# A change to a kernel

A Trainium2 kernel in raw Bass. Each change is traced through the code before it is run; then its result is given, and at the end why.

## The inputs

From the reference program:

~~~python
D_MODEL = 1024
BATCH = 1
SEQ = 256
DEPTH = 1
MEM_LEN = 256
HEAD_DIM = 64
N_HEADS = D_MODEL // HEAD_DIM
N_KV_GROUPS = 4
HEADS_PER_GROUP = N_HEADS // N_KV_GROUPS
CMP_BLOCK = 32
CMP_STRIDE = 16
SEL_BLOCK = 64
SEL_TOP_N = 16
WINDOW = 512
Q_BLOCK = 128
SEL_Q_CHUNK = 16
CONV_CH = D_MODEL
CONV_WIDTH = 31
X_HEADS = 4
X_HEAD_DIM = D_MODEL // X_HEADS
D_FF = int(math.ceil(8 * D_MODEL / 3 / 256)) * 256
REL_BUCKETS = 32
REL_MAX_DIST = 128
EPS = 1e-6
SPLIT_SIZES = (
    2 * CONV_CH,
    N_HEADS * HEAD_DIM,
    N_KV_GROUPS * HEAD_DIM,
    N_KV_GROUPS * HEAD_DIM,
    N_KV_GROUPS * HEAD_DIM,
    N_KV_GROUPS * HEAD_DIM,
    N_KV_GROUPS * HEAD_DIM,
    N_KV_GROUPS * HEAD_DIM,
    3 * N_HEADS,
    D_MODEL,
    D_MODEL,
)
N_IN = sum(SPLIT_SIZES)
SPLIT_POINTS = tuple(int(v) for v in np.cumsum(SPLIT_SIZES)[:-1])
D_MIX = D_MODEL
D_A = D_MIX // 2
D_B = D_MIX - D_A
A_GROUPS = 8
A_GROUP_DIM = D_A // A_GROUPS
CHUNK = 128
B_HEADS = 8
N_KEYS = 128
def setup_inputs(seed=0):
    out = dict(first_inputs(seed))
    for name, value in second_inputs(seed + 1).items():
        if name != "x":
            out[name + "_2"] = value
    return out
def setup_inputs(seed=0):
    import zlib
    import numpy as np
    out = dict(_drawn_inputs(seed))
    spreads = {}
    factors = {'norm_mix_g': 3.104,
     'conv_ln_g': 2.726,
     'norm_x_g': 6.649,
     'ln_v_g_2': 10.55,
     'ln_v_b_2': 9.861,
     'b_spatial_2': 10.412,
     'out_norm_a_g_2': 10.774,
     'out_norm_b_g_2': 10.305,
     'norm2_g_2': 9.936,
     'final_norm_g_2': 8.178,
     'conv_dw_b': 3.234,
     'conv_ln_b': 4.726,
     'norm_ffn_g': 4.305}
    for name, (base, spread) in spreads.items():
        noise = np.random.default_rng([zlib.crc32(name.encode()), seed]).standard_normal(out[name].shape)
        drawn = base * np.exp(spread * noise) if base else spread * noise
        out[name] = __import__('jax').numpy.asarray(drawn.astype(out[name].dtype))
    for name, factor in factors.items():
        out[name] = (out[name] * factor).astype(out[name].dtype)
    return out
~~~

## The kernel

This version passes the check below. Parts that the changes do not touch are left out, as marked.

~~~python
from contextlib import ExitStack
import math
import numpy as np
import concourse.bass as bass
from concourse import mybir
F32 = mybir.dt.float32
F32R = mybir.dt.float32r
U32 = mybir.dt.uint32
ALU = mybir.AluOpType
ACT = mybir.ActivationFunctionType
AX = mybir.AxisListType.X
P = 128
S = 256
TT = S // P
SHIFTS = 16
D = 1024
KC = D // P
RING = 4
EPS = 1e-6
NEG = -1e30
MAX_FLOOR = -1e29
G, R, HD = 4, 4, 64
NH = G * R
CONV_W = 31
CMP_BLOCK, CMP_STRIDE = 32, 16
NCMP = (S - CMP_BLOCK) // CMP_STRIDE + 1
XH, XHD = 4, 256
FC = 22
H2, HD2 = 8, 64
PH, TOPK, NK = 8, 16, 128
NEXP = 128
EARLY = NEXP // 2
TB = 4
# ... lines 34 to 40 stand in the diff
GATE_UNITS = 16 - len(HEADS_ALONE)
PWOUT = [(0, 0), (0, 1), (0, 2), (1, 0), (0, 3), (1, 1), (0, 4), (1, 2), (0, 5), (1, 3), (0, 6), (1, 4), (0, 7), (1, 5), (1, 6), (1, 7)]
for _name, _n in STAGES:
    FIRST[_name] = UNITS
    UNITS += _n
(G_MIX, G_X, G_FFN, G_FINAL, G_NORM1, G_NORM2, CONV_B, CONV_LNG, CONV_LNB, G_OUT2, G_BOTH) = range(11)
def build(nc, stream, xT_d, memT_d, cols_d, dw_d, onehot_d, relb_d, pos_d, w1_d, w2_d, ident_d, iota_d,
          lnv_d, rope_d, wsT_d, bs_d, lc_d, skT_d, fg_d, out_d):
    ctx = ExitStack()
    with ctx:
        def sb(name, shape, dt=F32):
            return ctx.enter_context(nc.sbuf_tensor(name, shape, dt))
        def sem(name):
            return ctx.enter_context(nc.semaphore(name))
# ... lines 55 to 57 left out
        a_hi = sb("operand_hi", [P, KC, S], F32R)
        a_lo = sb("operand_lo", [P, KC, S], F32R)
# ... lines 60 to 62 left out
        ident = sb("ident", [P, P])
        ones = sb("ones_mean", [P, P])
        std = sb("std", [P, S])
# ... lines 66 to 68 left out
        eps = sb("eps", [P, 1])
        mx = sb("row_max", [P, 2, 6])
        sums = sb("row_sum", [P, 2, 6])
        rinv = sb("row_scale", [P, 2, 6])
        def at(offset, *dims):
            n = int(np.prod(dims))
            v = arena[:, offset:offset + n]
            if len(dims) == 2:
                v = v.rearrange("p (a b) -> p a b", a=dims[0])
            elif len(dims) == 3:
                v = v.rearrange("p (a b c) -> p a b c", a=dims[0], b=dims[1])
            elif len(dims) == 4:
                v = v.rearrange("p (a b c d) -> p a b c d", a=dims[0], b=dims[1], c=dims[2])
            return v
        xT = at(0, KC, S)
# ... lines 84 to 91 left out
        bias = at(17408, NH, 384)
# ... lines 93 to 106 left out
        cols = at(32568, 11, KC)
# ... lines 108 to 116 left out
        ua, va = at(6144, TT, 512), at(7168, TT, 512)
        q2, k2, v2 = (at(8192 + 1024 * n, TT, 512) for n in range(3))
        wsT = at(11264, 8, P)
        lnv = at(12288, 2, 512)
        rope = at(13312, TT, 2, 32)
        bs = at(13440, 8)
        stat = at(13448, 32)
        qk2T = at(13824, 2, 4, S)
        lc = at(15872, TT, S)
        mix = at(16384, 2, TT, 512)
# ... lines 127 to 133 stand in the diff
        sc = at(20480, TT, 2 * PH, NK)
        cand = at(20480, TT * PH, TOPK, TOPK)
        rest = at(24576, 256)
# ... lines 137 to 155 left out
        bank = [ctx.enter_context(nc.psum_tensor(f"bank{b}", [P, 512], F32)) for b in range(8)]
        bias_d = nc.dram_tensor("bias_rows", [NH, SHIFTS, 512], F32, kind="Internal")
# ... lines 158 to 160 left out
        unit_done = sem("unit_done")
        bank_free = [sem(f"bank_free{b}") for b in range(8)]
        act_seq, dve_seq, pool_seq = sem("act_seq"), sem("dve_seq"), sem("pool_seq")
        consts_in, const2_in, lnv_in = sem("consts_in"), sem("const2_in"), sem("lnv_in")
# ... lines 165 to 169 left out
        col_sum = sem("col_sum")
# ... lines 171 to 175 left out
        opnd_hi = sem("opnd_hi")
# ... lines 177 to 214 left out
        stat_ready = sem("stat_ready")
        stat_std = sem("stat_std")
        ln2 = sem("ln2")
        mixed = sem("mixed")
        roped = sem("roped")
        qk_t = sem("qk_t")
        s2 = sem("s2")
        s2_biased = sem("s2_biased")
        s2_exp = sem("s2_exp")
        p2t = sem("p2t")
# ... lines 225 to 230 stand in the diff
        c_exp = sem("c_exp")
        c_sub = sem("c_sub")
        tile_act = sem("tile_act")
# ... lines 234 to 242 left out
        U = FIRST
        (O_MEM, O_MIX, O_CONV, O_Y, O_X, O_XO, O_FFN, O_2, O_MIX2, O_PEER, O_EXP) = range(11)
# ... lines 245 to 247 left out
        (N_MIX, N_X, N_FFN, N_2, N_PEER) = range(5)
        SQUARED = [1 + KC * (k - 1) for k in range(6)]
        uses, filled, base = [0] * 8, {}, {}
# ... lines 251 to 254 left out
        def emptied(eng, name):
            b, n = filled[name]
            eng.wait_ge(bank_free[b], n)
        block = ctx.enter_context(nc.Block())
        @block.sync
        def _(sp):
# ... lines 261 to 278 left out
        def _(pe):
            def take(b, name=None):
                if uses[b]:
                    pe.wait_ge(bank_free[b], uses[b])
                uses[b] += 1
                if name is not None:
                    filled[name] = (b, uses[b])
            def drained(*banks):
                for b in banks:
                    pe.wait_ge(bank_free[b], uses[b])
# ... lines 289 to 296 left out
            def project_cols(u, b, name=None, first=None):
                s = u % RING
                unit(u)
                take(b, name)
                for c in range(KC):
                    c0 = slice(c * P, (c + 1) * P)
                    if first is not None:
                        chunk_ready(first, c)
                    m = three(bank[b][:, 0:S], w_hi[:, s, c0], w_lo[:, s, c0], a_hi[:, c, :], a_lo[:, c, :],
                              c == 0, c == KC - 1)
                m.then_inc(unit_done, 1)
            def project_rows(u0, b, name, first=None):
                for t in range(TT):
                    take(b + t, (name, t))
                for j in range(4):
                    row_unit(u0, j, b, first)
# ... lines 313 to 327 left out
            def operand(k):
                if k in FROM_PSUM:
                    drained(4, 5, 6, 7)
                else:
                    pe.wait_ge(opnd_ready, READY[k])
            def norm(k, b=3):
                take(b, ("norm", k))
                for c in range(KC):
                    pe.wait_ge(norm_sq, SQUARED[k] + c + 1 if k else 1)
                    m = pe.matmul(bank[b][:, 0:S], ones[:], sq[:, c, :], start=c == 0, stop=c == KC - 1)
                m.then_inc(norm_sum, 1)
            def norm_cols(k, b):
                take(b, ("cols", k))
                for c in range(KC):
                    pe.wait_ge(norm_sq, SQUARED[k] + c + 1)
                    for t in range(TT):
                        m = pe.matmul(bank[b][:, 2 * t:2 * t + 2], sq[:, c, t * P:(t + 1) * P], mean2[:, c, :],
                                      start=c == 0 and t == 0, stop=c == KC - 1, skip_group_check=True)
                m.then_inc(col_sum, 1)
# ... lines 347 to 455 left out
            def rows_out(u, n, xh, xl, name, landed_bank):
                unit(u)
                if n == 0:
                    for b in range(4):
                        take(b, (name, b))
                for c in range(KC):
                    c0 = slice(c * P, (c + 1) * P)
                    m = three(bank[c // 2][:, (c % 2) * S:(c % 2 + 1) * S], w_hi[:, u % RING, c0], w_lo[:, u % RING, c0],
                              xh, xl, n == 0 and c % 2 == 0, n == KC - 1, skip_group_check=True)
                    if n == KC - 1 and c in (1, 3, 5):
                        m.then_inc(landed_bank, 1)
                m.then_inc(unit_done, 1)
# ... lines 468 to 536 left out
            def ffn_up(u, slot, b, free, first=None):
# ... lines 538 to 546 left out
                m.then_inc(unit_done, 1)
            def ffn_down(u, slot, f, par, first=False, last=False):
                pe.wait_ge(lo_ready, u + 1)
                pe.wait_ge(hid_ready, f + 1)
                for c in range(KC):
# ... lines 552 to 557 stand in the diff
                    b = 4 + 2 * ((k + 1) % 2)
                    for n in range(2):
                        had = uses[b + n] + (1 if (k + 1) % 2 == 0 else 0) + k // 2
                        ffn_up(i * 12 + (u0 + 2 + 3 * k + n), (u0 + 2 + 3 * k + n) % RING, b + n, i * 2 + had)
                    ffn_down(i * 12 + (u0 + 4 + 3 * k), (u0 + 4 + 3 * k) % RING, i * 4 + k, k % 2, first and k == 0)
# ... lines 563 to 572 left out
            f = FC - 1
            u = u0 + 2 + 3 * (f - 1)
            for n in range(2):
                ffn_up(u + n, (u + n) % RING, 6 + n, uses[6 + n] + f // 2)
            for b in (4, 5, 6, 7):
# ... lines 578 to 588 stand in the diff
                    take(6 + half, ("qk", n, half))
                    for j in range(2):
                        c = 2 * half + j
                        for t in range(TT):
                            src = (q2, k2)[n][:, t, c * P:(c + 1) * P]
# ... lines 594 to 660 stand in the diff
                take(b, ("sk", hp))
                for t in range(TT):
                    m = pe.matmul(bank[b][:, t * NK:(t + 1) * NK], qq[:, hp, t * P:(t + 1) * P], skT[:, hp % 2, :],
                                  start=True, stop=True)
# ... lines 665 to 673 stand in the diff
                        for half in range(2):
                            b = 2 * t + half
                            take(b)
                            for j in range(4):
                                pe.matmul(bank[b][:, j * P:(j + 1) * P], xT[:, 4 * half + j, t * P:(t + 1) * P], ident[:],
                                          start=j == 0, stop=False, skip_group_check=True)
            subkey_scores(2 * PH - 1)
            def expert_up(u, slot, b, free, first=None):
# ... lines 682 to 689 left out
                m.then_inc(unit_done, 1)
# ... lines 691 to 826 left out
        def _(act):
# ... lines 828 to 833 left out
            def hi_to(n):
                for u in range(rounded[0], min(n, UNITS)):
                    hi(u, u % RING)
                rounded[0] = max(rounded[0], n)
            def after(ins):
                ins.then_inc(act_seq, 1)
                seq[0] += 1
                act.wait_ge(act_seq, seq[0])
# ... lines 842 to 853 left out
            def norm(k, b=3):
                act.wait_ge(norm_sum, k + 1)
                act.activation(std[:], bank[b][:, 0:S], ACT.Sqrt, bias=eps[:, 0:1]).then_inc(bank_free[b], 1)
            def squares(c):
                act.activation(sq[:, c, :], xT[:, c, :], ACT.Square).then_inc(norm_sq, 1)
            def residual_squares(name):
                for j in range(KC):
                    hi_to(U[name] + j + RING)
                    emptied(act, (name, j))
                    squares(j)
            def scaled_operand(k, gain):
                operand(k, lambda c: xT[:, c, :], lambda c: None, scale=lambda c: cols[:, gain, c:c + 1])
            def operand(k, source, ready, first=0, scale=None):
                hi_to(FIRST_USE[k] + RING - 1)
                act.wait_ge(unit_done, FIRST_USE[k]) if FIRST_USE[k] else None
                for c in range(KC):
                    ready(c)
                    act.activation(a_hi[:, c, :], source(c), ACT.Copy, scale=1.0 if scale is None else scale(c))\
                       .then_inc(opnd_hi, 1)
            def normed_operand(k, n):
                operand(k, lambda c: hf[:, c, :], lambda c: act.wait_ge(norm_out, KC * n + c + 1))
            def row_std(v, n):
                act.wait_ge(stat_ready, n)
                act.activation(v, v, ACT.Sqrt, bias=eps[:, 0:1]).then_inc(stat_std, 1)
# ... lines 878 to 987 left out
            def tail_operand(name, k, gain, released):
                act.wait_ge(unit_done, FIRST_USE[k] - 1)
                for c in range(KC):
                    emptied(act, (name, c // 2))
                    if c == released:
                        act.wait_ge(unit_done, FIRST_USE[k])
                    act.activation(a_hi[:, c, :], xT[:, c, :], ACT.Copy, scale=cols[:, gain, c:c + 1]).then_inc(opnd_hi, 1)
                for c in range(KC):
                    squares(c)
            tail_operand("wout", O_X, G_X, None)
            def x_exp(h):
# ... lines 999 to 1002 left out
                for t in range(TT):
                    ins = act.activation(xprob[:, s, t * S:(t + 1) * S], bank[6][:, t * S:(t + 1) * S], ACT.Exp,
                                         bias=mx[:, s, t:t + 1], accum_out=sums[:, s, t:t + 1])
# ... lines 1006 to 1011 left out
            def x_hi(h):
                for k in range(2):
# ... lines 1014 to 1016 left out
                    act.activation(dst[:, c, :], bank[(4 if h else 2) + k][:, 0:S], ACT.Copy).then_inc(opnd_hi, 1)
# ... lines 1018 to 1046 left out
            def ffn_hi(par, f):
                act.wait_ge(ffn_prod, f + 1)
                act.activation(h_hi[:, par, :], act2[:, par, :], ACT.Copy).then_inc(hid_hi, 1)
# ... lines 1050 to 1064 left out
            f = FC - 1
            u = u0 + 2 + 3 * (f - 1)
            rounded[0] = u + 3
            hi_to(u + RING)
            ffn_silu(1, n0[2] + 1 + f // 2)
# ... lines 1070 to 1080 stand in the diff
            act.activation(pcol, pcol, ACT.Sqrt).then_inc(col_std, 1)
            act.wait_ge(col_std, 4)
            def copy_scaled(name, dst, col, func=ACT.Copy):
                from_unit(U[name] + 3)
# ... lines 1085 to 1092 stand in the diff
            def rotated_copies(n):
                for half in range(2):
                    act.wait_ge(qk_t, 2 * n + half + 1)
# ... lines 1096 to 1104 stand in the diff
                for t in range(TT):
# ... lines 1106 to 1135 stand in the diff
                act.activation(sc[:, :, hp, :], bank[b][:, 0:S].rearrange("p (t k) -> p t k", t=TT), ACT.Copy)\
# ... lines 1137 to 1142 stand in the diff
            normed_operand(O_EXP, 1)
            u0 = U["expert_u"]
            def early_gelu(i, k):
                u = u0 + k
                hi(i * RING + (u + 3), (u + 3) % RING)
                act.wait_ge(unit_done, i * RING + (u + 1))
                tile = wall[:, bass.ds(i * RING + k, 1), :].rearrange("p a t -> p (a t)")
                act.activation(tile, bank[4 + k % 2][:, 0:S], ACT.Gelu_apprx_tanh).then_inc(bank_free[4 + k % 2], 1)
# ... lines 1151 to 1154 left out
            for t in range(TT):
                act.activation(pick[:, 2, t, :], pick[:, 2, t, :], ACT.Exp, scale=rcol[:, t:t + 1]).then_inc(c_exp, 1)
# ... lines 1157 to 1168 left out
            for n in range(BLOCKS):
# ... lines 1170 to 1176 left out
                act.wait_ge(unit_done, u0 + n + 1)
                if gated < S:
                    act.activation(wall[:, EARLY + n, gated:S], bank[4 + q][:, gated:S], ACT.Gelu_apprx_tanh)
                act.activation(bank[4 + q][:, 0:gated], bank[4 + q][:, 0:gated], ACT.Gelu_apprx_tanh).then_inc(tile_act, 1)
            u0 = U["expert_v"]
            def down(i, k):
                n = i * RING + k
                act.wait_ge(unit_done, n + u0)
# ... lines 1185 to 1197 left out
            for n in range(NEXP - RING, NEXP - 1):
                act.wait_ge(unit_done, u0 + n)
                hidden_hi(n + 1, (n + 1) % 2)
# ... lines 1201 to 1207 stand in the diff
            def lo(u, slot):
                dve.wait_ge(hi_ready, u + 1)
                dve.tensor_tensor(w_lo[:, slot, :], raw[:, slot, :], w_hi[:, slot, :].bitcast(F32), ALU.subtract)\
                   .then_inc(lo_ready, 1)
            def lo_to(n):
                for u in range(split_done[0], min(n, UNITS)):
                    lo(u, u % RING)
                split_done[0] = max(split_done[0], n)
            def after(ins):
                ins.then_inc(dve_seq, 1)
                seq[0] += 1
                dve.wait_ge(dve_seq, seq[0])
            def from_unit(u):
                lo_to(u + RING)
                dve.wait_ge(unit_done, u + 1)
            def rstd(b_name):
                emptied(dve, b_name)
                after(dve.reciprocal(std[:], std[:]))
# ... lines 1226 to 1230 left out
            def scaled_rest(k, gain):
                lo_to(FIRST_USE[k] + RING - 1)
                for c in range(KC):
                    dve.wait_ge(opnd_hi, KC * k + c + 1)
                    dve.scalar_tensor_tensor(a_lo[:, c, :], xT[:, c, :], cols[:, gain, c:c + 1], a_hi[:, c, :].bitcast(F32),
                                             ALU.mult, ALU.subtract).then_inc(opnd_ready, 1)
            def operand_rest(k, source):
                lo_to(FIRST_USE[k] + RING - 1)
                h0 = KC * k
                for c in range(KC):
                    dve.wait_ge(opnd_hi, h0 + c + 1)
                    dve.tensor_tensor(a_lo[:, c, :], source(c), a_hi[:, c, :].bitcast(F32), ALU.subtract)\
                       .then_inc(opnd_ready, 1)
            def residual(name):
                for j in range(KC):
                    from_unit(U[name] + j)
                    b, _ = filled[(name, j)]
                    dve.tensor_tensor(xT[:, j, :], bank[b][:, 0:S], xT[:, j, :], ALU.add).then_inc(bank_free[b], 1)
                for j in range(KC):
                    emptied(dve, (name, j))
# ... lines 1251 to 1262 left out
            def glu(j):
                dve.wait_ge(unit_done, U["uconv"] + 2 * j + 2)
                emptied(dve, ("uconv", 2 * j + 1))
                b, _ = filled[("uconv", 2 * j)]
# ... lines 1267 to 1269 left out
            def tap(n):
# ... lines 1271 to 1273 left out
                if k == 0:
                    ins = dve.tensor_scalar(cacc[:, c, :], v, w, cols[:, CONV_B, c:c + 1], ALU.mult, ALU.add)
# ... lines 1276 to 1404 left out
            def tail_rest(name, landed_bank, k, gain):
                lo_to(FIRST_USE[k] + RING - 1)
                add_bank(name, 0, landed_bank, FIRST_USE[k])
                add_bank(name, 1, landed_bank, FIRST_USE[k])
                rest_bank(name, 0, k, gain)
                add_bank(name, 2, landed_bank, FIRST_USE[k])
                rest_bank(name, 1, k, gain)
                add_bank(name, 3, landed_bank, FIRST_USE[k])
                rest_bank(name, 2, k, gain)
                rest_bank(name, 3, k, gain)
# ... lines 1415 to 1470 left out
            def ffn_pre(u, par):
                dve.wait_ge(unit_done, u + 1)
                dve.tensor_tensor(act2[:, par, :], bank[4 + 2 * par][:, 0:S], std[:], ALU.mult)\
                   .then_inc(bank_free[4 + 2 * par], 1)
            def ffn_gate(u, par, f, n):
                dve.wait_ge(unit_done, u + 2)
# ... lines 1477 to 1480 left out
                dve.tensor_tensor(act2[:, par, :], gate[:, par, :], act2[:, par, :], ALU.mult).then_inc(ffn_prod, 1)
# ... lines 1482 to 1500 left out
            f = FC - 1
            u = u0 + 2 + 3 * (f - 1)
            split_done[0] = u + 3
            lo_to(u + RING)
            ffn_pre(u, 1)
# ... lines 1506 to 1519 stand in the diff
            b, _ = filled[("cols", N_2)]
            dve.tensor_tensor(pcol, bank[6][:, 1:2 * TT:2], pcol, ALU.add).then_inc(bank_free[b], 1)
            emptied(dve, ("cols", N_2))
            dve.tensor_copy(stat[:, 28:30], pcol).then_inc(col_std, 1)
            dve.wait_ge(col_std, 2)
# ... lines 1525 to 1532 stand in the diff
                after(dve.bn_stats(stat[:, 8 + 6 * t:14 + 6 * t], va[:, t, :]))
                dve.bn_aggr(stat[:, 2 * t:2 * t + 2], stat[:, 8 + 6 * t:14 + 6 * t]).then_inc(stat_ready, 1)
            lo_to(U["q2"] + 1 + RING)
            var = stat[:, 0:4].rearrange("p (t a) -> p t a", a=2)[:, :, 1]
            dve.wait_ge(stat_std, 1)
            after(dve.reciprocal(var, var))
            for t in range(TT):
# ... lines 1540 to 1542 left out
                dve.tensor_tensor(va[:, t, :], va[:, t, :], lnv[:, 1, :], ALU.add).then_inc(ln2, 1)
                lo_to(U["q2"] + 2 + t + RING)
            dve.wait_ge(const2_in, 96)
            def rotate(name, rows, t):
# ... lines 1547 to 1551 left out
                for k, dst in enumerate((tmpA, tmpB)):
                    ins = dve.tensor_tensor(dst[:, t, :].rearrange("p (a b) -> p a b", b=32), x3,
                                            rope[:, t, k, :].unsqueeze(1).to_broadcast([P, 16, 32]), ALU.mult)
                after(ins)
                after(dve.tensor_tensor(xh[:, :, 0, :], ca[:, :, 0, :], sa[:, :, 1, :], ALU.subtract))
                ins = dve.tensor_tensor(xh[:, :, 1, :], ca[:, :, 1, :], sa[:, :, 0, :], ALU.add)
                if t == 0:
# ... lines 1559 to 1640 stand in the diff
            dve.reciprocal(rcol, rcol).then_inc(col_std, 1)
            def top16(x, values, places, spare):
                after(dve.max(values[:, 0:8], x))
# ... lines 1644 to 1669 left out
            dve.tensor_tensor(pick[:, 2, :, :].rearrange("p t (h k) -> p (t h) k", k=TOPK), cval,
                              cval[:, :, 0:1].to_broadcast([P, TT * PH, TOPK]), ALU.subtract).then_inc(c_sub, 1)
# ... lines 1672 to 1696 left out
            def build_hots(n):
# ... lines 1698 to 1700 left out
                for j in range(TB):
                    token = slice(n * TB + j, n * TB + j + 1)
                    ins = dve.tensor_scalar(row_hot[q][j], iota_k[:], routeT[:, 0, token], routeT[:, 2, token], ALU.is_equal, ALU.mult)
                ins.then_inc(hot_ready, 1)
# ... lines 1705 to 1711 left out
            def gate_tile(n):
# ... lines 1713 to 1716 left out
                dve.tensor_tensor(v, bank[4 + q][:, 0:TB * (n + 1)], v, ALU.mult).then_inc(bank_free[4 + q], 1)
            def hidden_lo(n, par):
                dve.wait_ge(ehid_hi, n + 1)
                dve.tensor_tensor(h_lo[:, par, :], wall[:, bass.ds(n, 1), :].rearrange("p a t -> p (a t)"),
                                  h_hi[:, par, :].bitcast(F32), ALU.subtract).then_inc(ehid_ready, 1)
# ... lines 1722 to 1746 left out
            dve.wait_ge(unit_done, UNITS)
            for t in range(TT):
                for half in range(2):
                    after(dve.tensor_copy(fin[:, t, half * 512:(half + 1) * 512], bank[2 * t + half][:, :]))
            dve.tensor_tensor_reduce(fsq[:, 0, :], fin[:, 0, :], fin[:, 0, :], 1.0 / D, 0.0, ALU.mult, ALU.add, sums[:, 0, 0:1])\
# ... lines 1752 to 1758 stand in the diff
                dve.scalar_tensor_tensor(fin[:, t, :], fin[:, t, :], sums[:, 0, t:t + 1], fg, ALU.mult, ALU.mult).then_inc(fin_out, 1)
def c_units(w):
    k, n = w.shape
    return w.reshape(KC, P, n // P, P).transpose(2, 1, 0, 3).reshape(n // P, P, D)
def r_units(w):
    return w.reshape(4, 2, P, 512).transpose(0, 2, 1, 3).reshape(4, P, D)
# ... lines 1765 to 1771 left out
def kernel(**inputs):
# ... lines 1773 to 1786 left out
    ffn = [fa[0], fb[0]]
# ... lines 1788 to 1791 left out
    w2i = a["w_in_2"][0]
    eu = a["expert_u_2"][0].reshape(NEXP, P, KC, P).transpose(0, 3, 2, 1).reshape(NEXP, P, D)
    ev = a["expert_v_2"][0].reshape(NEXP, P, D)
    stream = np.concatenate([
        c_units(xkv[:, :D]), r_units(xkv[:, D:D + 512]), r_units(xkv[:, D + 512:]), c_units(wkc), c_units(wvc),
# ... lines 1797 to 1804 stand in the diff
        np.concatenate([a["out_norm_a_g_2"][0], a["out_norm_b_g_2"][0]]))], axis=1)
    onehot = np.zeros((32, 512), np.float32)
    m = np.arange(S)
# ... lines 1808 to 1810 left out
    lc = np.where(seen > 0, np.log(np.maximum(seen, 1)), NEG).astype(np.float32).reshape(TT, P, S).transpose(1, 0, 2)
# ... lines 1812 to 1814 left out
    host = {
# ... lines 1816 to 1818 left out
        "ident": np.eye(P, dtype=np.float32), "iota": np.tile(np.arange(P, dtype=np.float32), (P, 1)),
# ... lines 1820 to 1832 left out
~~~

## The check

Each version is built for the chip and then run in the instruction-level simulator with its race detector on. The run must end, and the outputs must be finite and agree with the reference within bounds. A version can fail by a data race, a semaphore race, a deadlock, NaN or inf, wrong values, a read of memory that it has not written, or a refusal by the build. The simulator fills memory that was never written with NaN and refuses most reads of bytes that still belong to an earlier tile.

## Change 1, to the kernel above

~~~diff
--- before.py
+++ after.py
@@ -34,7 +34,7 @@
 BLOCKS = S // TB
 STAGES = [("xk", 8), ("xv", 8), ("kc", 2), ("vc", 2), ("uconv", 16), ("q", 8), ("ks", 2), ("kw", 2), ("gates", 1), ("v", 4),
           ("gattn", 8), ("gconv", 8), ("pwout", 16), ("xq", 8), ("xo", 8),
-          ("ffn", 3 * FC), ("va", 4), ("q2", 4), ("k2", 4), ("v2", 4), ("ua", 4), ("wout2", 8),
+          ("ffn", 3 * FC), ("va", 4), ("q2", 4), ("k2", 4), ("ua", 4), ("v2", 4), ("wout2", 8),
           ("wq2", 2 * PH), ("expert_u", NEXP), ("expert_v", NEXP)]
 FIRST, UNITS = {}, 0
 HEADS_ALONE = (5, 10, 15)
@@ -127,7 +127,8 @@
         tmpA = at(18432, TT, 512)
         tmpB = at(19456, TT, 512)
         prob2 = at(20480, 2, 512)
-        pT2 = at(21504, 2, 512)
+        pT2 = at(21504, 8, 512)
+        rinv8 = at(13480, 8, 2)
         qq = at(16384, 2 * PH, S)
         eq = at(16384, P, TOPK)
         prod = at(18432, PH, TOPK, TOPK)
@@ -225,6 +226,9 @@
         o2 = sem("o2")
         mix_ready = sem("mix_ready")
         mix_t = sem("mix_t")
+        mix_split = sem("mix_split")
+        wout2_bank = sem("wout2_bank")
+        ffn_bank = sem("ffn_bank")
         sk_s = sem("sk_s")
         routed = sem("routed")
         route_t = sem("route_t")
@@ -552,6 +556,8 @@
                     c0 = slice(c * P, (c + 1) * P)
                     m = three(bank[c // 2][:, (c % 2) * S:(c % 2 + 1) * S], w_hi[:, slot, c0], w_lo[:, slot, c0],
                               h_hi[:, par, :], h_lo[:, par, :], first and c % 2 == 0, last, skip_group_check=True)
+                    if last and c in (1, 3, 5):
+                        m.then_inc(ffn_bank, 1)
                 m.then_inc(unit_done, 1)
             def ffn_four(i, first=False):
                 for k in range(4):
@@ -578,11 +584,11 @@
                 uses[b] += FC // 2
             ffn_down(u + 2, (u + 2) % RING, f - 1, (f - 1) % 2)
             ffn_down(u + 3, (u + 3) % RING, f, f % 2, last=True)
+            project_rows(U["va"], 4, "va", O_2)
             norm_cols(N_2, 6)
-            project_rows(U["va"], 0, "va", O_2)
             norm(N_2, 7)
-            project_rows(U["q2"], 2, "q2")
-            project_rows(U["k2"], 0, "k2")
+            project_rows(U["q2"], 0, "q2")
+            project_rows(U["k2"], 2, "k2")
             def rotated_transposes(n):
                 pe.wait_ge(roped, n + 1)
                 for half in range(2):
@@ -594,67 +600,78 @@
                             m = pe.transpose(bank[6 + half][:, j * S + t * P:j * S + (t + 1) * P], src, ident[:])
                     m.then_inc(qk_t, 1)
             rotated_transposes(0)
-            project_rows(U["v2"], 4, "v2")
+            project_rows(U["ua"], 4, "ua")
             rotated_transposes(1)
-            drained(0, 1, 6, 7)
+            pe.wait_ge(ln2, TT)
+            pe.wait_ge(const2_in, 96)
+            for t in range(TT):
+                take(t, ("mixed", t))
+                for g in range(8):
+                    m = pe.matmul(bank[t][:, g * 64:(g + 1) * 64], wsT[:, g, :], va[:, t, g * 64:(g + 1) * 64], start=True, stop=True)
+                m.then_inc(mixed, 1)
+            drained(6, 7)
             def scores2(h):
-                r, c, b = slice((h % 2) * HD2, (h % 2 + 1) * HD2), h // 2, h % 2
-                take(b, ("s2", h))
+                r, c = slice((h % 2) * HD2, (h % 2 + 1) * HD2), h // 2
+                take(4, ("s2", h))
                 for t in range(TT):
-                    m = pe.matmul(bank[b][:, t * S:(t + 1) * S], qk2T[r, 0, c, t * P:(t + 1) * P], qk2T[r, 1, c, :],
+                    m = pe.matmul(bank[4][:, t * S:(t + 1) * S], qk2T[r, 0, c, t * P:(t + 1) * P], qk2T[r, 1, c, :],
                                   start=True, stop=True)
                 m.then_inc(s2, 1)
+            def transposes2(h):
+                pe.wait_ge(s2_exp, h + 1)
+                take(5, ("p2t", h))
+                for kt in range(2):
+                    for t in range(TT):
+                        m = pe.transpose(bank[5][:, kt * S + t * P:kt * S + (t + 1) * P],
+                                         prob2[:, h % 2, t * S + kt * P:t * S + (kt + 1) * P], ident[:])
+                m.then_inc(p2t, 1)
             def values2(h):
-                s = h % 2
+                b = 6 + h % 2
                 emptied(pe, ("p2t", h))
-                take(4 + s, ("o2", h))
+                if h == 0:
+                    for t in range(TT):
+                        emptied(pe, ("v2", t))
+                take(b, ("o2", h))
                 for t in range(TT):
                     for kt in range(2):
-                        m = pe.matmul(bank[4 + s][:, t * HD2:(t + 1) * HD2], pT2[:, s, kt * S + t * P:kt * S + (t + 1) * P],
+                        m = pe.matmul(bank[b][:, t * HD2:(t + 1) * HD2], pT2[:, h, kt * S + t * P:kt * S + (t + 1) * P],
                                       v2[:, kt, h * HD2:(h + 1) * HD2], start=kt == 0, stop=kt == 1)
                 m.then_inc(o2, 1)
+            def mix_transposes(half):
+                pe.wait_ge(mix_ready, TT * (half + 1))
+                for c in range(4 * half, 4 * half + 4):
+                    drained(c)
+                    for t in range(TT):
+                        m = pe.transpose(bank[c][:, t * P:(t + 1) * P], mix[:, c // 4, t, (c % 4) * P:(c % 4 + 1) * P], ident[:])
+                    m.then_inc(mix_t, 1)
+            def mix_out(n):
+                pe.wait_ge(mix_split, max(n + 1, 4))
+                rows_out(U["wout2"] + n, n, a_hi[:, n, :], a_lo[:, n, :], "wout2", wout2_bank)
             scores2(0)
-            for h in range(H2):
-                s = h % 2
+            for t in range(TT):
+                take(2 + t, ("v2", t))
+            for h in range(4):
+                row_unit(U["v2"], h, 2)
+                scores2(h + 1)
+                transposes2(h)
+            values2(0)
+            values2(1)
+            scores2(5)
+            values2(2)
+            transposes2(4)
+            values2(3)
+            mix_transposes(0)
+            for h in range(5, H2):
+                mix_out(h - 5)
                 if h + 1 < H2:
                     scores2(h + 1)
-                if h == 0:
-                    for t in range(TT):
-                        take(6 + t, ("ua", t))
-                if h < 4:
-                    row_unit(U["ua"], h, 6)
-                if h == 6:
-                    pe.wait_ge(ln2, TT)
-                    pe.wait_ge(const2_in, 96)
-                    for t in range(TT):
-                        take(6 + t, ("mixed", t))
-                        for g in range(8):
-                            m = pe.matmul(bank[6 + t][:, g * 64:(g + 1) * 64], wsT[:, g, :], va[:, t, g * 64:(g + 1) * 64],
-                                          start=True, stop=True)
-                        m.then_inc(mixed, 1)
-                pe.wait_ge(s2_exp, h + 1)
-                take(2 + s, ("p2t", h))
-                for kt in range(2):
-                    for t in range(TT):
-                        m = pe.transpose(bank[2 + s][:, kt * S + t * P:kt * S + (t + 1) * P],
-                                         prob2[:, s, t * S + kt * P:t * S + (kt + 1) * P], ident[:])
-                m.then_inc(p2t, 1)
-                if h:
-                    values2(h - 1)
+                transposes2(h)
+                values2(h - 1)
             values2(H2 - 1)
-            pe.wait_ge(mix_ready, 2 * TT)
-            for c in range(KC):
-                b = 4 + cj % 4
-                cj += 1
-                take(b, ("mixT", c))
-                for t in range(TT):
-                    m = pe.transpose(bank[b][:, t * P:(t + 1) * P], mix[:, c // 4, t, (c % 4) * P:(c % 4 + 1) * P], ident[:])
-                m.then_inc(mix_t, 1)
-            operand(O_MIX2)
-            for n in range(8):
-                project_cols(U["wout2"] + n, 4 + cj % 4, ("wout2", n))
-                cj += 1
-            norm_cols(N_PEER, 6)
+            mix_out(3)
+            mix_transposes(1)
+            for n in range(4, 8):
+                mix_out(n)
             def subkey_scores(hp):
                 b = 6 + hp % 2
                 emptied(pe, ("wq2", hp))
@@ -665,9 +682,10 @@
                 m.then_inc(sk_s, 1)
             for n in range(2 * PH):
                 project_cols(U["wq2"] + n, 4 + n % 2, ("wq2", n), O_PEER if n == 0 else None)
-                if n == 0:
+                if n == 1:
+                    norm_cols(N_PEER, 6)
                     norm(N_PEER, 7)
-                else:
+                if n:
                     subkey_scores(n - 1)
                 if n == 2:
                     for t in range(TT):
@@ -1070,11 +1088,8 @@
             hi_to(u + 1 + RING)
             ffn_hi(1, f)
             hi_to(U["va"] + RING - 1)
-            for b in range(4):
-                emptied(act, ("ffn", b))
-                for c in (2 * b, 2 * b + 1):
-                    squares(c)
-            scaled_operand(O_2, G_BOTH)
+            tail_operand("ffn", O_2, G_BOTH, None)
+            hi_to(U["va"] + 3 + RING)
             pcol, pcolq = stat[:, 24:26], stat[:, 26:28]
             act.wait_ge(col_sum, 1)
             act.wait_ge(col_std, 1)
@@ -1085,8 +1100,9 @@
                 for t in range(TT):
                     b, _ = filled[(name, t)]
                     act.activation(dst[:, t, :], bank[b][:, :], func, scale=col[:, t:t + 1]).then_inc(bank_free[b], 1)
+            norm(N_2, 7)
             copy_scaled("va", va, pcol, ACT.Gelu_apprx_tanh)
-            norm(N_2, 7)
+            hi_to(U["q2"] + 1 + RING)
             row_std(stat[:, 0:4].rearrange("p (t a) -> p t a", a=2)[:, :, 1], TT)
             copy_scaled("q2", q2, pcolq)
             copy_scaled("k2", k2, pcol)
@@ -1096,9 +1112,8 @@
                     act.activation(qk2T[:, n, 2 * half:2 * half + 2, :].rearrange("p a b -> p (a b)"), bank[6 + half][:, :],
                                    ACT.Copy).then_inc(bank_free[6 + half], 1)
             rotated_copies(0)
-            copy_scaled("v2", v2, pcol)
+            copy_scaled("ua", ua, pcol, ACT.Gelu_apprx_tanh)
             rotated_copies(1)
-            hi_to(U["ua"] + RING)
             def exp2(h):
                 s = h % 2
                 act.wait_ge(s2_biased, h + 1)
@@ -1106,30 +1121,34 @@
                     v = prob2[:, s, t * S:(t + 1) * S]
                     ins = act.activation(v, v, ACT.Exp, bias=mx[:, s, t:t + 1], accum_out=sums[:, s, t:t + 1])
                 ins.then_inc(s2_exp, 1)
+            def probs_copy(h):
+                act.wait_ge(p2t, h + 1)
+                act.activation(pT2[:, h, :], bank[5][:, :], ACT.Copy).then_inc(bank_free[5], 1)
+            def mix_hi(half):
+                for c in range(4 * half, 4 * half + 4):
+                    act.wait_ge(mix_t, c + 1)
+                    act.activation(a_hi[:, c, :], bank[c][:, 0:S], ACT.Copy, scale=cols[:, G_OUT2, c:c + 1]).then_inc(opnd_hi, 1)
             exp2(0)
-            for h in range(H2):
-                s = h % 2
+            for h in range(4):
+                hi_to(U["v2"] + h + 1 + RING)
+                probs_copy(h)
+                exp2(h + 1)
+            copy_scaled("v2", v2, pcol)
+            exp2(5)
+            probs_copy(4)
+            row_std(stat[:, 4:6], TT + 1)
+            mix_hi(0)
+            for h in range(5, H2):
+                hi_to(U["wout2"] + h - 5 + 1 + RING)
                 if h + 1 < H2:
                     exp2(h + 1)
-                act.wait_ge(p2t, h + 1)
-                if h >= 2:
-                    act.wait_ge(o2, h - 1)
-                act.activation(pT2[:, s, :], bank[2 + s][:, :], ACT.Copy).then_inc(bank_free[2 + s], 1)
-                if h < 4:
-                    hi_to(U["ua"] + h + 1 + RING)
-                if h == 4:
-                    copy_scaled("ua", ua, pcol, ACT.Gelu_apprx_tanh)
-            row_std(stat[:, 4:8], TT + 1)
-            for c in range(KC):
-                act.wait_ge(mix_t, c + 1)
-                b, _ = filled[("mixT", c)]
-                act.activation(a_hi[:, c, :], bank[b][:, 0:S], ACT.Copy, scale=cols[:, G_OUT2, c:c + 1]).then_inc(opnd_hi, 1)
-            residual_squares("wout2")
-            scaled_operand(O_PEER, G_NORM2)
+                probs_copy(h)
+            row_std(stat[:, 6:8], TT + 2)
+            hi_to(U["wout2"] + 3 + 1 + RING)
+            mix_hi(1)
+            hi_to(U["wq2"] + RING - 1)
+            tail_operand("wout2", O_PEER, G_NORM2, KC - 1)
             rcol = sums[:, 1, 0:TT]
-            act.wait_ge(col_sum, 2)
-            act.activation(rcol, bank[6][:, 0:2 * TT:2], ACT.Sqrt, bias=eps[:, 0:1]).then_inc(bank_free[6], 1)
-            norm(N_PEER, 7)
             def subkey_copy(hp):
                 act.wait_ge(sk_s, hp + 1)
                 b, _ = filled[("sk", hp)]
@@ -1137,6 +1156,10 @@
                    .then_inc(bank_free[b], 1)
             for j in range(2 * PH):
                 copy_cols("wq2", j, qq[:, j, :])
+                if j == 1:
+                    act.wait_ge(col_sum, 2)
+                    act.activation(rcol, bank[6][:, 0:2 * TT:2], ACT.Sqrt, bias=eps[:, 0:1]).then_inc(bank_free[6], 1)
+                    norm(N_PEER, 7)
                 if j:
                     subkey_copy(j - 1)
             subkey_copy(2 * PH - 1)
@@ -1201,7 +1224,7 @@
                 hi_end = u0 + n + 3
                 if hi_end < UNITS:
                     hi(hi_end, hi_end % RING)
-            row_std(sums[:, 0, 0:TT], TT + 2)
+            row_std(sums[:, 0, 0:TT], TT + 3)
         @block.vector
         def _(dve):
             split_done, seq = [0], [0]
@@ -1506,14 +1529,8 @@
             ffn_gate(u, 1, f, n0[3] + 1 + f // 2)
             lo_to(u + 1 + RING)
             hidden_rest(1, hid_hi, hid_ready, FC)
-            lo_to(U["va"] + RING - 1)
-            dve.wait_ge(unit_done, U["va"])
-            for b in range(4):
-                v = xT[:, 2 * b:2 * b + 2, :].rearrange("p a b -> p (a b)")
-                dve.tensor_tensor(v, v, bank[b][:, :], ALU.add).then_inc(bank_free[b], 1)
-            for b in range(4):
-                emptied(dve, ("ffn", b))
-            scaled_rest(O_2, G_BOTH)
+            tail_rest("ffn", ffn_bank, O_2, G_BOTH)
+            lo_to(U["va"] + 3 + RING)
             pcol, pcolq = stat[:, 24:26], stat[:, 26:28]
             dve.wait_ge(col_sum, 1)
             after(dve.tensor_scalar(pcol, bank[6][:, 0:2 * TT:2], EPS, EPS * EPS, ALU.mult, ALU.add))
@@ -1525,8 +1542,9 @@
             dve.reciprocal(pcol, pcol).then_inc(col_std, 1)
             dve.wait_ge(col_std, 3)
             dve.tensor_scalar(pcolq, pcol, HD2 ** -0.5, None, ALU.mult).then_inc(col_std, 1)
-            for j in range(4):
-                lo_to(U["va"] + j + RING)
+            rstd(("norm", N_2))
+            for c in range(KC):
+                dve.scalar_tensor_tensor(xT[:, c, :], xT[:, c, :], cols[:, G_FINAL, c:c + 1], std[:], ALU.mult, ALU.mult)
             dve.wait_ge(lnv_in, 32)
             for t in range(TT):
                 emptied(dve, ("va", t))
@@ -1559,82 +1577,91 @@
                     after(ins)
                 else:
                     ins.then_inc(roped, 1)
-            for name, rows, beside in (("q2", q2, "k2"), ("k2", k2, "v2")):
+            for name, rows, beside in (("q2", q2, "k2"), ("k2", k2, "ua")):
                 lo_to(U[beside] + RING)
                 rotate(name, rows, 0)
                 lo_to(U[beside] + 1 + RING)
                 rotate(name, rows, 1)
                 lo_to(U[beside] + 2 + RING)
                 lo_to(U[beside] + 3 + RING)
-            lo_to(U["ua"] + RING)
             def bias2(h):
                 s = h % 2
                 dve.wait_ge(s2, h + 1)
                 if h >= 2:
                     dve.wait_ge(p2t, h - 1)
                 for t in range(TT):
-                    ins = dve.tensor_tensor_reduce(prob2[:, s, t * S:(t + 1) * S], bank[s][:, t * S:(t + 1) * S], lc[:, t, :],
+                    ins = dve.tensor_tensor_reduce(prob2[:, s, t * S:(t + 1) * S], bank[4][:, t * S:(t + 1) * S], lc[:, t, :],
                                                    1.0, -3e38, ALU.add, ALU.max, mx[:, s, t:t + 1])
-                ins.then_inc(bank_free[s], 1)
+                ins.then_inc(bank_free[4], 1)
                 emptied(dve, ("s2", h))
                 dve.tensor_scalar(mx[:, s, 0:TT], mx[:, s, 0:TT], -1.0, None, ALU.mult).then_inc(s2_biased, 1)
             def inverse_sums(h):
                 dve.wait_ge(s2_exp, h + 1)
-                after(dve.reciprocal(rinv[:, h % 2, 0:TT], sums[:, h % 2, 0:TT]))
+                after(dve.reciprocal(rinv8[:, h, :], sums[:, h % 2, 0:TT]))
             def values_scaled(h):
-                s = h % 2
+                b = 6 + h % 2
                 dve.wait_ge(o2, h + 1)
                 for t in range(TT):
-                    ins = dve.tensor_scalar(mix[:, 1, t, h * HD2:(h + 1) * HD2], bank[4 + s][:, t * HD2:(t + 1) * HD2],
-                                            rinv[:, s, t:t + 1], None, ALU.mult)
-                ins.then_inc(bank_free[4 + s], 1)
+                    ins = dve.tensor_scalar(mix[:, 1, t, h * HD2:(h + 1) * HD2], bank[b][:, t * HD2:(t + 1) * HD2],
+                                            rinv8[:, h, t:t + 1], None, ALU.mult)
+                ins.then_inc(bank_free[b], 1)
                 emptied(dve, ("o2", h))
-            def residual_scaled(first, last):
-                for c in range(first, last):
-                    dve.scalar_tensor_tensor(xT[:, c, :], xT[:, c, :], cols[:, G_FINAL, c:c + 1], std[:], ALU.mult, ALU.mult)
-            bias2(0)
-            for h in range(H2):
-                if h:
-                    inverse_sums(h - 1)
-                if h + 1 < H2:
-                    bias2(h + 1)
-                if h:
-                    values_scaled(h - 1)
-                if h < 4:
-                    lo_to(U["ua"] + h + 1 + RING)
-                if h == 0:
-                    rstd(("norm", N_2))
-                elif h < 5:
-                    residual_scaled(2 * (h - 1), 2 * h)
-            for t in range(TT):
+            def spatial_gate(t):
                 emptied(dve, ("ua", t))
                 dve.wait_ge(mixed, t + 1)
                 for g in range(8):
                     g0 = slice(g * 64, (g + 1) * 64)
-                    ins = dve.scalar_tensor_tensor(mix[:, 0, t, g0], bank[6 + t][:, g0], bs[:, g:g + 1], ua[:, t, g0],
+                    ins = dve.scalar_tensor_tensor(mix[:, 0, t, g0], bank[t][:, g0], bs[:, g:g + 1], ua[:, t, g0],
                                                    ALU.add, ALU.mult)
-                ins.then_inc(bank_free[6 + t], 1)
+                ins.then_inc(bank_free[t], 1)
                 emptied(dve, ("mixed", t))
-            inverse_sums(H2 - 1)
+            def mix_squares(half):
+                for t in range(TT):
+                    n = 4 + 2 * half + t
+                    after(dve.tensor_tensor_reduce(tmpA[:, t, :], mix[:, half, t, :], mix[:, half, t, :], 1.0 / 512, 0.0, ALU.mult,
+                                                   ALU.add, stat[:, n:n + 1]))
+                dve.tensor_copy(stat[:, 20 + half:21 + half], stat[:, 5 + 2 * half:6 + 2 * half]).then_inc(stat_ready, 1)
+            def mix_scaled(half):
+                dve.wait_ge(stat_std, 2 + half)
+                after(dve.reciprocal(stat[:, 4 + 2 * half:6 + 2 * half], stat[:, 4 + 2 * half:6 + 2 * half]))
+                for t in range(TT):
+                    dve.tensor_scalar(mix[:, half, t, :], mix[:, half, t, :], stat[:, 4 + 2 * half + t:5 + 2 * half + t], None, ALU.mult)\
+                       .then_inc(mix_ready, 1)
+            def mix_lo(half):
+                for c in range(4 * half, 4 * half + 4):
+                    dve.wait_ge(opnd_hi, KC * O_MIX2 + c + 1)
+                    dve.scalar_tensor_tensor(a_lo[:, c, :], bank[c][:, 0:S], cols[:, G_OUT2, c:c + 1], a_hi[:, c, :].bitcast(F32),
+                                             ALU.mult, ALU.subtract).then_inc(mix_split, 1)
+            bias2(0)
+            for h in range(4):
+                lo_to(U["v2"] + h + RING)
+                bias2(h + 1)
+                inverse_sums(h)
+                if h in (0, 1):
+                    spatial_gate(h)
+                if h == 2:
+                    mix_squares(0)
+            lo_to(U["wout2"] + RING)
+            values_scaled(0)
+            bias2(5)
+            inverse_sums(4)
+            mix_scaled(0)
+            for h in (1, 2, 3):
+                values_scaled(h)
+            mix_lo(0)
+            for h in range(5, H2):
+                lo_to(U["wout2"] + h - 5 + 1 + RING)
+                if h + 1 < H2:
+                    bias2(h + 1)
+                inverse_sums(h)
+                values_scaled(h - 1)
             values_scaled(H2 - 1)
-            for k in range(2):
-                for t in range(TT):
-                    after(dve.tensor_tensor_reduce(tmpA[:, 0, :], mix[:, k, t, :], mix[:, k, t, :], 1.0 / 512, 0.0, ALU.mult,
-                                                   ALU.add, stat[:, 4 + 2 * k + t:5 + 2 * k + t]))
-            dve.tensor_copy(stat[:, 20:21], stat[:, 7:8]).then_inc(stat_ready, 1)
-            dve.wait_ge(stat_std, 2)
-            after(dve.reciprocal(stat[:, 4:8], stat[:, 4:8]))
-            for k in range(2):
-                for t in range(TT):
-                    dve.tensor_scalar(mix[:, k, t, :], mix[:, k, t, :], stat[:, 4 + 2 * k + t:5 + 2 * k + t], None, ALU.mult)\
-                       .then_inc(mix_ready, 1)
-            for c in range(KC):
-                dve.wait_ge(opnd_hi, KC * O_MIX2 + c + 1)
-                b, _ = filled[("mixT", c)]
-                dve.scalar_tensor_tensor(a_lo[:, c, :], bank[b][:, 0:S], cols[:, G_OUT2, c:c + 1], a_hi[:, c, :].bitcast(F32),
-                                         ALU.mult, ALU.subtract).then_inc(bank_free[b], 1)
-            residual("wout2")
-            scaled_rest(O_PEER, G_NORM2)
+            mix_squares(1)
+            lo_to(U["wout2"] + 3 + RING)
+            mix_scaled(1)
+            lo_to(U["wout2"] + 3 + 1 + RING)
+            mix_lo(1)
+            tail_rest("wout2", wout2_bank, O_PEER, G_NORM2)
             after(dve.tensor_copy(iota_k[:], iota))
             rcol = sums[:, 1, 0:TT]
             emptied(dve, ("cols", N_PEER))
@@ -1752,7 +1779,7 @@
                .then_inc(fin_copy, 1)
             dve.tensor_tensor_reduce(fsq[:, 1, :], fin[:, 1, :], fin[:, 1, :], 1.0 / D, 0.0, ALU.mult, ALU.add, sums[:, 0, 1:2])\
                .then_inc(stat_ready, 1)
-            dve.wait_ge(stat_std, 3)
+            dve.wait_ge(stat_std, 4)
             after(dve.reciprocal(sums[:, 0, 0:TT], sums[:, 0, 0:TT]))
             dve.wait_ge(fg_in, 16)
             for t in range(TT):
@@ -1797,8 +1824,8 @@
         c_units(glu), c_units(wq[:, feats]), c_units(wks), c_units(wkw), c_units(gates),
         r_units(np.concatenate([wvs, wvw], axis=1)), c_units(wga[:, feats]), c_units(wgc[:, feats]),
         np.stack([(pw, wout)[kind][n] for kind, n in PWOUT]), c_units(a["xq_w"][0]), a["xo_w"][0].reshape(KC, P, D),
-        np.stack(ffn)] + [r_units(w2i[:, 512 * n:512 * (n + 1)]) for n in (1, 2, 3, 4, 0)] + [
-        c_units(a["w_out_2"][0]), c_units(a["w_query_2"][0]), eu, ev])
+        np.stack(ffn)] + [r_units(w2i[:, 512 * n:512 * (n + 1)]) for n in (1, 2, 3, 0, 4)] + [
+        a["w_out_2"][0].reshape(KC, P, D), c_units(a["w_query_2"][0]), eu, ev])
     cols = np.stack([chunks(v)[:, :, 0] for v in (
         a["norm_mix_g"][0], a["norm_x_g"][0], a["norm_ffn_g"][0], a["final_norm_g"], a["norm1_g_2"][0], a["norm2_g_2"][0],
         a["conv_dw_b"][0], a["conv_ln_g"][0], a["conv_ln_b"][0],
~~~

### Trace

1. Diff inventory, in order.
 - STAGES swaps `ua` and `v2`; the host stream order becomes (1,2,3,0,4).
 - `pT2` grows to 8 slots (21504..25600); `rinv8` is new at 13480..13496.
 - New semaphores: `mix_split`, `wout2_bank`, `ffn_bank`. The last `ffn_down` increments `ffn_bank` at c = 1, 3, 5.
 - PE banks: va 4/5, q2 0/1, k2 2/3, ua 4/5, mixed 0/1, scores 4, probability transposes 5, values 6/7, v2 2/3, mix transposes 0..7, wout2 through `rows_out` in 0..3. `norm_cols`/`norm` of N_PEER move to n == 1.
 - ACT: `tail_operand` for O_2 and O_PEER, `probs_copy`, `mix_hi`, split `row_std`.
 - DVE: `tail_rest` twice, xT scaling moved early, split squares, scaling and low parts; final `stat_std` wait 4.
 - Host: `w_out_2` as `reshape(KC, P, D)`.

2. Weights. Slices 1,2,3,0,4 pair with va,q2,k2,ua,v2, so ua gets slice 0 and v2 slice 4 as before. `rows_out` uses `w_hi[:, u % RING, c0]` as lhsT, partitions being contraction rows n*128.., with `a_hi[:, n, :]` moving. Unit n of the row reshape is exactly those rows. Output chunk c lands in bank c//2, half c%2, with start only at n == 0 and c even, so the second half finds clear bits and overwrites, as the Trainium skill's PSUM page describes. The layout closes.

3. Tail of the ffn. Does ACT overwrite `a_hi` too early? `tail_operand` waits `unit_done >= U["va"] - 1`; only the last down unit, which reads `h_hi`/`h_lo`, can still run. `ffn_bank` reaches 1, 2, 3 as banks 0, 1, 2 finish. The body of `add_bank` is left out. The readers of xT in `squares` wait on `emptied(act, (name, c // 2))`.

4. Tail of wout2. Unit 7 reads `a_hi[:, 7, :]` while unit_done is U["wq2"]-1. The argument `KC - 1` makes ACT wait for `FIRST_USE[k]` before chunk 7, and `a_lo` chunk 7 follows through `opnd_hi`. Chunks 0..6 belong to finished units. Closed.

5. The early xT scaling. `rstd(("norm", N_2))` waits for ACT's Sqrt of bank 7 into std and then inverts it. `col_sum` 1 needed all eight squares, so ACT no longer reads xT. PE does not read `xT` here. The scaling writes nothing under a live reader.

6. Ring progress, front part. ACT `hi_to(U["va"]+7)` needs unit va+2; DVE has split va+0..2 in `tail_rest` and continues to va+6. Then q2 at 0/1 needs banks freed by the ffn tail, k2 at 2/3 likewise. Before `row_std`, ACT reaches q2+4 and DVE `lo_to(U["q2"]+5)` matches it. `rotated_copies(0)` needs `roped` 1, given before DVE turns to ua. Units ua+0..2 are already rounded by the k2 copy. ua takes 4/5 after va's copies. No cycle.

7. Head loop, h = 0..3. `scores2(0)` takes bank 4 after ua's copy. ACT h = 0: `hi_to(v2+5)` needs unit v2+0, issued first by PE. DVE `lo_to(v2+4)` needs v2+3, rounded in the same trip. h = 3: ACT rounds v2+7 after unit v2+3; DVE splits through v2+6, then wout2+3 after the loop. Could exp2(2) overwrite `sums[:, 0]` before `inverse_sums(0)`? It waits `s2_biased` 3, from bias2(2), which follows inverse_sums(0). prob2 reuse: bias2(h) waits `p2t >= h-1`, e.g. bias2(5) waits 4, the transpose of head 3.

8. The middle. PE: values2(0), values2(1), scores2(5), values2(2), transposes2(4), values2(3). values2(2) needs bank 6 from values_scaled(0), which DVE runs first. values2(3) needs bank 7 from values_scaled(1), after mix_scaled(0). That needs `stat_std` 2, after ACT's exp2(5) and probs_copy(4). Those need bias2(5), already passed, and transposes2(4), ahead of values2(3) on PE. The suspected cycle opens out.

9. Mix transposes without `take`. `drained(c)` requires banks 0/1 freed by `spatial_gate` and 2/3 by the v2 copy. ACT reads bank c, then DVE after `opnd_hi` 64+c+1, then `mix_split`. `mix_out(0)` waits 4, so all four banks are read before the start matmuls. Half 1 drains 4..7; mix_out(7) waits 8, hence later takes of 4..7 are behind those reads too. `mix_hi(0)` writes `a_hi` after `mix_t`, issued behind the last v2 unit; the tensor page gives matmuls completing in program order.

10. h = 5..7. mix_out(0..2) use units split by `lo_to(U["wout2"]+RING)`; ACT rounds wout2+4..6 after units 0..2. wout2+7 follows mix_out(3), which sits before mix_transposes(1). bias2(6) waits p2t 5, bias2(7) waits 6. values2(h-1) has banks from values_scaled(h-3). All meet.

11. Counts. `stat_ready`: 2 from bn_aggr, 3, 4 from the halves, 5 final, against TT, TT+1, TT+2, TT+3. `stat_std`: 1, 2, 3, 4 match. `mix_ready` 2 and 4 match TT*(half+1). Each squares reduction has `after`, so the stat columns are complete before the increment. `opnd_hi` still gets eight for O_MIX2.

12. N_PEER at n == 1. ACT copies wq2 0 and 1, then frees 6 and 7, before subkey_copy(0). PE takes 6 for subkey_scores(0) only then. DVE waiting on cols holds back the splits from wq2+3 on; PE needs wq2+0, 1, already split. No deadlock.

13. Space. `rinv8` starts where `stat` ends (13448+32 = 13480) and ends before `qk2T` at 13824. `pT2` meets `sc`, `cand` and `rest`, written only once wq2 work has begun. Lines 137 to 155 are left out, so any resident constant in 24832..25600 cannot be excluded, though nothing printed puts one there.

14. Weighing. No printed line gives a fault. The riskiest new access is the untaken transpose into banks 0..3 followed by `rows_out`; `pe.wait_ge(mix_split, max(n + 1, 4))` closes it. The residual risk is the unseen layout beside `pT2` and the body of `add_bank`. The forecast is a pass.

Verdict before the run: it passes the check (chance of passing: 83 in 100).

### Result

The version passed the check. It also gave the right result on a Trainium2 chip.

## Why change 1 passed

A near version deadlocked:

~~~text
DeadlockException: Deadlock detected!
simulate(): machine quiescent with 13 timeline(s) still parked — deadlock:
  Core 0: DVE waits for ACT, ACT waits for PE, PE waits for DVE.
  The program has branches, so an instruction said to be still to come may never run.
  Core 0: DVE is stuck at I-10383 (TensorTensor, kernel.py:1233): hi_ready (Sem104) is 191 and must be >= 192. ACT I-7798 (Activation, kernel.py:851) would add 1, but ACT is stuck at it; 107 more instructions would add to it.
[cut]
~~~

From that version to this one:

~~~diff
--- before.py
+++ after.py
@@ -641,5 +641,5 @@
                 pe.wait_ge(mix_ready, TT * (half + 1))
                 for c in range(4 * half, 4 * half + 4):
-                    take(c, ("mixT", c))
+                    drained(c)
                     for t in range(TT):
                         m = pe.transpose(bank[c][:, t * P:(t + 1) * P], mix[:, c // 4, t, (c % 4) * P:(c % 4 + 1) * P], ident[:])
~~~

The place most easily broken is the bank accounting in `mix_transposes`. `take(c, ...)` waits on `bank_free[c]` and raises `uses[c]`, so a later release must follow. The transposed banks have none: `mix_hi` increments `opnd_hi`, `mix_lo` increments `mix_split`. `drained(c)` performs the same wait and leaves `uses[c]` alone. Read-before-overwrite is ordered by `pe.wait_ge(mix_split, max(n + 1, 4))`: four low parts are done before `rows_out` starts banks 0 to 3.

The near version had `take(c, ("mixT", c))`. Its `rows_out` at n == 0 then calls `take(b, (name, b))` and wants one increment of `bank_free[0]` more than the releases ahead of it give. Unit `wout2`+0, number 187 by the stage sizes, never completes. ACT's `hi_to(U["wout2"] + h - 5 + 1 + RING)` at h = 5 reaches unit 191, which likely needs the slot of 187. DVE's `lo` of unit 191 waits `hi_ready` >= 192, and the message shows 191. The message says that PE waits for DVE, but its printed part names no PE instruction, so the `take` of bank 0 is the likely one; bank 0's last counted release is DVE's, in `spatial_gate`.

The deciding rule is in the code: each counted use of a bank needs one `bank_free` increment before the next `take` or `drained` on that bank can pass.

The trace in hindsight. The forecast was right. Step 9 reached the deciding place: mix transposes use `drained(c)`, and `mix_split` orders the reads. It did not say that `drained` leaves `uses` unchanged, which is what the near version lost. One statement is false: step 6, "given before DVE turns to ua". `lo_to(U["k2"] + 1 + RING)` splits unit k2+4, which is ua+0, before `rotate("q2", rows, 1)` gives `roped` 1; the conclusion stands. Step 3 left `add_bank` open and step 13 left the layout beside `pT2` open; both rested on left-out lines. The pass, on the simulator and a chip, shows no failure from either.

To carry over. When a hand-off replaces a bank's release with another semaphore and a later `take` or `drained` on that bank follows, check that the writer of that bank waits without raising the use count, and that the next writer's waits show the last read complete, for instance a wait on the semaphore that the last reader raises.
